# A change to a kernel

A Trainium2 kernel in Tile. Each change is traced through the code before it is run; then its result is given, and at the end why.

## The inputs

From the reference program:

~~~python
D_MODEL = 2048
BATCH = 1
SEQ = 512
DEPTH = 1
MIX_WIDTH = D_MODEL
ATTN_WIDTH = MIX_WIDTH // 2
SSM_WIDTH = MIX_WIDTH - ATTN_WIDTH
ATTN_HEAD_DIM = 128
ATTN_HEADS = ATTN_WIDTH // ATTN_HEAD_DIM
MOBA_BLOCK = 256
MOBA_TOPK = 3
Q_CHUNK = 32
SSM_HEAD_DIM = 64
SSM_HEADS = SSM_WIDTH // SSM_HEAD_DIM
SSM_GROUPS = 2
SSM_HEADS_PER_GROUP = SSM_HEADS // SSM_GROUPS
SSM_STATE = 128
SSM_CONV = 4
SSD_CHUNK = 128
XBC_WIDTH = SSM_WIDTH + 2 * SSM_GROUPS * SSM_STATE
IN_COLS = 3 * ATTN_WIDTH + SSM_WIDTH + XBC_WIDTH + SSM_HEADS
SPLIT_POINTS = (ATTN_WIDTH, 2 * ATTN_WIDTH, 3 * ATTN_WIDTH,
                3 * ATTN_WIDTH + SSM_WIDTH, 3 * ATTN_WIDTH + SSM_WIDTH + XBC_WIDTH)
D_FF = 5632
FFN_CONV = 3
EPS = 1e-6
kernel_name = "hymba_moba_ssd_convglu"
_drawn_inputs = setup_inputs
def setup_inputs(seed: int = 0) -> dict:
    key = jax.random.key(seed)
    ks = jax.random.split(key, 17)
    def nrm(k, shape, scale):
        return jax.random.normal(k, shape, jnp.float32) * scale
    x = nrm(ks[0], (BATCH, SEQ, D_MODEL), 1.0)
    norm1_w = 1.0 + nrm(ks[1], (DEPTH, D_MODEL), 0.02)
    w_in = nrm(ks[2], (DEPTH, D_MODEL, IN_COLS), D_MODEL ** -0.5)
    q_norm_w = 1.0 + nrm(ks[3], (DEPTH, ATTN_HEAD_DIM), 0.02)
    k_norm_w = 1.0 + nrm(ks[4], (DEPTH, ATTN_HEAD_DIM), 0.02)
    ssm_conv_w = nrm(ks[5], (DEPTH, SSM_CONV, XBC_WIDTH), SSM_CONV ** -0.5)
    ssm_conv_b = nrm(ks[6], (DEPTH, XBC_WIDTH), 0.02)
    dt0 = jnp.exp(jax.random.uniform(ks[7], (DEPTH, SSM_HEADS), jnp.float32,
                                     minval=math.log(1e-3), maxval=math.log(1e-1)))
    dt_bias = dt0 + jnp.log(-jnp.expm1(-dt0))
    a_log = jnp.log(jax.random.uniform(ks[8], (DEPTH, SSM_HEADS), jnp.float32, minval=1.0, maxval=16.0))
    d_skip = 1.0 + nrm(ks[9], (DEPTH, SSM_HEADS), 0.1)
    ssm_norm_w = 1.0 + nrm(ks[10], (DEPTH, SSM_WIDTH), 0.02)
    w_out = nrm(ks[11], (DEPTH, MIX_WIDTH, D_MODEL), MIX_WIDTH ** -0.5)
    norm2_w = 1.0 + nrm(ks[12], (DEPTH, D_MODEL), 0.02)
    w_up = nrm(ks[13], (DEPTH, D_MODEL, 2 * D_FF), D_MODEL ** -0.5)
    ffn_conv_w = nrm(ks[14], (DEPTH, FFN_CONV, 2 * D_FF), FFN_CONV ** -0.5)
    ffn_conv_b = nrm(ks[15], (DEPTH, 2 * D_FF), 0.02)
    w_down = nrm(ks[16], (DEPTH, D_FF, D_MODEL), D_FF ** -0.5)
    return {"x": x, "norm1_w": norm1_w, "w_in": w_in, "q_norm_w": q_norm_w, "k_norm_w": k_norm_w,
            "ssm_conv_w": ssm_conv_w, "ssm_conv_b": ssm_conv_b, "dt_bias": dt_bias, "a_log": a_log,
            "d_skip": d_skip, "ssm_norm_w": ssm_norm_w, "w_out": w_out, "norm2_w": norm2_w,
            "w_up": w_up, "ffn_conv_w": ffn_conv_w, "ffn_conv_b": ffn_conv_b, "w_down": w_down}
def setup_inputs(seed=0):
    import zlib
    import numpy as np
    out = dict(_drawn_inputs(seed))
    spreads = {}
    factors = {'norm1_w': 2.95,
     'q_norm_w': 8.0,
     'k_norm_w': 8.0,
     'ssm_conv_b': 3.015,
     'ssm_norm_w': 4.67,
     'norm2_w': 4.558,
     'ffn_conv_b': 4.542,
     'd_skip': 24.324}
    for name, (base, spread) in spreads.items():
        noise = np.random.default_rng([zlib.crc32(name.encode()), seed]).standard_normal(out[name].shape)
        drawn = base * np.exp(spread * noise) if base else spread * noise
        out[name] = __import__('jax').numpy.asarray(drawn.astype(out[name].dtype))
    for name, factor in factors.items():
        out[name] = (out[name] * factor).astype(out[name].dtype)
    return out
~~~

## The kernel

This version passes the check below. Parts that the changes do not touch are left out, as marked.

~~~python
import math
from contextlib import ExitStack
import concourse.bass as bass
import concourse.tile as tile
from concourse import mybir
from concourse._compat import with_exitstack
import concourse._compat as _compat
def _warn_once_fixed(msg, *args, **kwargs):
    kwargs.pop("level", None)
    pass
_compat.warn_once_per_call_stack = _warn_once_fixed
_compat.log.warn_once_per_call_stack = _warn_once_fixed
try:
    import concourse.bass as _b
    _b.log.warn_once_per_call_stack = _warn_once_fixed
except Exception:
    pass
F32 = mybir.dt.float32
F32R = mybir.dt.float32r
BF = mybir.dt.bfloat16
AF = mybir.ActivationFunctionType
OP = mybir.AluOpType
AX = mybir.AxisListType
D = 2048
S = 512
NK = D // 128
DH = 128
NH = 8
FF = 5632
NF = FF // 128
EPS = 1e-6
W_OFF, X_OFF, F_OFF = 20, 36, 4
HALF = 288
NEG = -1e30
# ... lines 35 to 39 left out
NPC = _n
_PC["fcw"], _PC["fcb"], NPF = 0, 264, 352
OT = [x for j in range(8) for x in (j, j + 8)]
PASSES = [(0, 7), (7, 8), (15, 7)]
KT1, KT3, K11, KT2, K21, K22, KT4 = range(7)
PLACE = [4, 5, 0, 6, 2, 3, 7]
KIND = {"P5": KT1, "P7": KT3, "P1": K11, "P6": KT2, "P2": K21, "P3": K22, "P4": KT4}
def plan():
    L = []
    def fm(c0):
        L.extend(("fm", c0, h) for h in range(2))
    XB = 4096
# ... lines 52 to 54 left out
    def pair(p):
        h = 2 * p
        fm(h * DH), fm(1024 + h * DH), fm(h * DH + DH)
        L.extend(("v", p, k) for k in range(0, NK, 4))
        fm(1024 + h * DH + DH)
# ... lines 60 to 66 left out
OK_ORDER = list(range(8, 16)) + list(range(8))
def layout(x, norm1_w, w_in, q_norm_w, k_norm_w, ssm_conv_w, ssm_conv_b, dt_bias, a_log,
# ... lines 69 to 72 left out
    W = w_in[0].reshape(NK, 128, -1)
    def pack(blk):
        return blk.transpose(1, 0, 2).reshape(128, -1)
# ... lines 76 to 92 left out
    first = [np.concatenate([Wo[OK_ORDER[k:k + 2], :, t] for t in OT[:4]], axis=2) for k in range(0, NK, 2)]
# ... lines 94 to 96 left out
    wu = c(Wu.transpose(4, 3, 0, 2, 1, 5).reshape(-1, 128, 1024))
# ... lines 98 to 100 left out
    pf = np.zeros((128, NPF), x.dtype)
    def put(name, arr, pp=pp):
        pp[:, _PC[name]:_PC[name] + arr.shape[1]] = arr
    put("nw1", norm1_w[0].reshape(16, 128).T)
# ... lines 105 to 116 left out
    def __init__(self, eng, key, clk):
        self.eng, self.key, self.clk = eng, key, clk
# ... lines 119 to 135 left out
    def __getattr__(self, name):
        fn = getattr(self.eng, name)
        def call(out, *args, **kw):
            c = self.clk
            t = c[self.key]
            if c["last"][0] != self.key and self.key != "pe":
                t = max(t, c["last"][1])
            c[self.key] = t + self.cost(name, out, args)
            c["last"] = (self.key, c[self.key])
            return fn(out, *args, **kw)
        return call
@with_exitstack
def body(ctx, tc, xT, wi, wz, wo, wu, wd0, wd1, wd2, pp, pf, outT, dbg={}):
    nc = tc.nc
    clk = {"pe": 0.0, "act": 0.0, "dve": 0.0, "pool": 0.0, "last": ("pe", 0.0)}
    V, A_, T, G = (Paced(e, k, clk) for e, k in
                   ((nc.vector, "dve"), (nc.scalar, "act"), (nc.tensor, "pe"), (nc.gpsimd, "pool")))
    consts = ctx.enter_context(tc.tile_pool(name="consts", bufs=1))
    pstack = ExitStack()
    psum = pstack.enter_context(tc.tile_pool(name="psum", bufs=4, space=bass.MemoryType.PSUM))
    dram = ctx.enter_context(tc.tile_pool(name="scratch", bufs=1, space=bass.MemoryType.DRAM))
    ab, cw, work = ExitStack(), ExitStack(), ExitStack()
    wpool = ab.enter_context(tc.tile_pool(name="w", bufs=3))
    abp = ab.enter_context(tc.tile_pool(name="ab", bufs=1))
    cpool = cw.enter_context(tc.tile_pool(name="c", bufs=1, side="right"))
    wk = work.enter_context(tc.tile_pool(name="work", bufs=1, side="right"))
    ctx.enter_context(tc.manual_schedule())
    def acc_tile():
        return psum.tile([128, 512], F32, name="acc", bufs=5)
    def sm_tile():
        return psum.tile([128, 512], F32, name="sm", bufs=3)
    RW = 1024
    BEHIND = 2.5
    pieces = []
    raw_q = []
    state = {"dma": 0, "split": 0}
    def add_chunk(src, width, cuts, uses):
        ci = len(raw_q)
        raw_q.append((src, width))
        o = 0
        for w, u in zip(cuts, uses):
            pieces.append((ci, o, w, u))
            o += w
    raws, his, ready = {}, {}, {}
    def issue_dma(upto):
        while state["dma"] <= min(upto, len(raw_q) - 1):
            ci = state["dma"]
            src, width = raw_q[ci]
            r = wpool.tile([128, RW], F32, name="raw")
            if ci == 0:
                nc.sync.dma_start(r[:, :512], src[:, :512])
                nc.sync.dma_start(r[:, 512:width], src[:, 512:])
            else:
                nc.sync.dma_start(r[:, :width], src)
            raws[ci] = r
            state["dma"] += 1
    def issue_split(upto):
        while state["split"] <= min(upto, len(pieces) - 1):
# ... lines 194 to 196 left out
            h, l = (wpool.tile([128, 640], F32R, name=n)[:, W_OFF:] for n in ("hi", "lo"))
# ... lines 198 to 208 left out
    def dump(n, ap):
        if n in dbg:
            nc.sync.dma_start(dbg[n], ap)
    A, B = ([abp.tile([128, S + 64], F32R, name="%s%d" % (n, k))[:, X_OFF:X_OFF + S] for k in range(NK)]
            for n in "AB")
    C = [cpool.tile([128, S], F32, name=f"C{k}") for k in range(NK)]
    par = consts.tile([128, NPC], F32, name="par")
    identf = consts.tile([128, 128], F32, name="identf")
    identb = consts.tile([128, 128], BF, name="identb")
    tri = consts.tile([128, 128], F32, name="tri")
    ones = consts.tile([128, 128], F32, name="ones")
    maskb = consts.tile([128, 256], BF, name="maskb")
    rbc = consts.tile([128, S], F32, name="rbc")
    rstd = consts.tile([128, 4], F32, name="rstd")
    epsms = consts.tile([128, 4], F32, name="epsms")
    nhalf = consts.tile([128, 8], F32, name="nhalf")
    ebase = consts.tile([128, 1], F32, name="ebase")
    ea_log = consts.tile([128, 16], F32, name="ea_log")
    def pc(name, i=0, n=1):
        o = _PC[name] + i
        return (p2["par"] if name[0] == "f" else par)[:, o:o + n]
    def make_consts():
# ... lines 231 to 242 left out
        V.memset(maskb[:, 128:], NEG)
    def stat_mm(ssq, p=None):
        p = sm_tile() if p is None else p
        for t in range(4):
            T.matmul(p[:, t:t + 1], ssq[:, t * 128:(t + 1) * 128], ones[:, 0:1], start=True, stop=True)
        V.tensor_scalar(rstd, p[:, 0:4], 1.0 / D, EPS, op0=OP.mult, op1=OP.add)
    def stat_bc(p=None):
        p = sm_tile() if p is None else p
        for t in range(4):
            T.transpose(p[:, t * 128:(t + 1) * 128], rstd[:, t:t + 1].to_broadcast([128, 128]), identf)
        A_.activation(rbc, p, AF.Copy)
    def g_norm1(ssq):
        yield
        stat_mm(ssq)
        V.tensor_scalar(epsms, rstd, EPS, None, op0=OP.mult)
        G.tensor_tensor(rstd, rstd, nhalf[:, 0:4], op=OP.pow)
        G.tensor_tensor(ea_log, ebase.to_broadcast([128, 16]), pc("alog", 0, 16), op=OP.pow)
        yield
        stat_bc()
        st["n1"] = True
    def tmp():
        return wk.tile([128, 516], F32, name="t", bufs=5)
    u_t = wk.tile([128, 516], F32, name="u")
    st = {}
    gens = []
    def spawn(g, urgent=False):
        step([g, 0.0, urgent, 0])
    def step(e):
# ... lines 271 to 286 left out
        elif say == "later":
            e[2] = False
    def advance(force=False):
        for e in list(gens):
            e[3] += 1
            ready_ = clk["pe"] >= e[1]
            if force or (e[2] and (ready_ or e[3] > 1)) or \
                    (ready_ and max(clk["act"], clk["dve"]) < clk["pe"] + BEHIND):
                step(e)
    locks = set()
    def lock(n):
        while n in locks:
            yield
        locks.add(n)
    def ssm_group(g):
        return dict(xs=wk.tile([128, 4, 512], F32, name="xs"),
                    Bf=wk.tile([128, S], F32, name="Bf"), Bt=wk.tile([128, 4, 128], F32, name="Bt"),
                    Cf=wk.tile([128, S], F32, name="Cf"), sz=wk.tile([128, 4, 512], F32, name="sz"))
# ... lines 305 to 326 left out
    dtr = wk.tile([128, 4, 16], F32, name="dtr")
    loga = wk.tile([128, 4, 16], F32, name="loga")
    def g_dt():
# ... lines 330 to 332 left out
        xde = wk.tile([128, 512], F32, name="xde")
        na, e, s, s2, q = (xde[:, i * 64:(i + 1) * 64] for i in range(5))
# ... lines 335 to 338 left out
        V.tensor_scalar(s, e, 2.0, None, op0=OP.add)
        V.reciprocal(s, s)
        V.tensor_tensor(s, e, s, op=OP.mult)
        V.tensor_tensor(s2, s, s, op=OP.mult)
# ... lines 343 to 345 left out
        V.scalar_tensor_tensor(q, q, 1.0, s, op0=OP.add, op1=OP.mult)
        V.tensor_scalar(d, d, 0.0, None, op0=OP.max)
        V.scalar_tensor_tensor(d, q, 2.0, d, op0=OP.mult, op1=OP.add)
# ... lines 349 to 351 left out
    def g_ssm(g, sg):
# ... lines 353 to 355 left out
        acs = wk.tile([128, 4, 8], F32, name="acs")
        ex = wk.tile([128, 3, 4, 8], F32, name="ex")
        la = wk.tile([128, 4, 8], F32, name="la")
# ... lines 359 to 367 left out
        V.tensor_tensor(fl(1), fl(2), fl(0), op=OP.subtract)
        A_.activation(ex, ex, AF.Exp)
        h = wk.tile([128, 512], F32, name="h")
        yield
        pr = sm_tile()
        T.transpose(pr[:32, :128], acs.rearrange("p a b -> p (a b)"), identf)
        row = wk.tile([32, 128], F32, name="row")
        V.tensor_copy(row, pr[:32, :128])
        drow = dram.tile([4, 8, 128], F32, name="drow%d" % g)
# ... lines 377 to 386 left out
        for c in range(4):
            cs = slice(c * 128, (c + 1) * 128)
            E = [wk.tile([128, 4, 128], F32, name="E", bufs=2) for _ in range(2)]
# ... lines 390 to 399 left out
            xdt = wk.tile([128, 512], F32, name="xdt")
            xde = wk.tile([128, 512], F32, name="xde")
# ... lines 402 to 412 left out
            y = wk.tile([128, 512], F32, name="y")
# ... lines 414 to 432 left out
            ss = wk.tile([128, 1], F32, name="ss", bufs=2)
# ... lines 434 to 446 left out
    def g_q(acc, hd):
        qh = wk.tile([128, S], F32R, name="qh", bufs=2)
        ql = wk.tile([128, S], F32R, name="ql", bufs=2)
        A_.activation(qh, acc, AF.Copy, scale=pc("qw"))
# ... lines 451 to 455 left out
        scq = wk.tile([128, 4], F32, name="scq", bufs=3)
# ... lines 457 to 463 left out
    def g_head(acc, hd):
        kt = wk.tile([128, S], F32, name="kt")
        A_.activation(kt, acc, AF.Copy, scale=pc("kw"))
# ... lines 467 to 469 left out
        rk = wk.tile([128, 4], F32, name="rk", bufs=2)
# ... lines 471 to 480 left out
        kh = wk.tile([128, S], F32R, name="kh")
        kl = wk.tile([128, S], F32R, name="kl")
        V.tensor_tensor(kt, kt, p, op=OP.mult)
        A_.activation(kh, kt, AF.Copy)
        V.tensor_tensor(kl, kt, kh.bitcast(F32), op=OP.subtract)
        qh, ql = hd["q"]
        for half in range(2):
# ... lines 488 to 490 left out
            Pt = [wk.tile([128, 512], F32, name="P", bufs=2) for _ in range(nb_)]
            def pv(i):
                return Pt[i][:, :w] if half else Pt[0][:, i * 256:(i + 1) * 256]
            ps = [sm_tile() for _ in range(nb_)]
            def sv(i):
                return ps[i][:, :w] if half else ps[0][:, i * 256:(i + 1) * 256]
            mx = wk.tile([128, 2], F32, name="mx", bufs=2)
            sm = wk.tile([128, 2], F32, name="sum", bufs=2)
            nb = wk.tile([128, 2], F32, name="nb", bufs=2)
# ... lines 500 to 522 left out
            ph = wk.tile([128, 4, 256], F32R, name="PTh")
            pl = wk.tile([128, 4, 256], F32R, name="PTl")
# ... lines 525 to 547 left out
        st["head%d" % hd["i"]] = True
    def mm3(out, ah, al, bh, bl, first, last):
        T.matmul(out, ah, bh, start=first, stop=False)
        T.matmul(out, ah, bl, start=False, stop=False)
        T.matmul(out, al, bh, start=False, stop=last)
    def fm_uses(R, k0, nks, nk_tot, box, done):
        uses = []
        for nk in nks:
            def use(h, l, k0=k0, nk=nk):
                if k0 == 0:
                    box["acc"] = acc_tile()
                for kk in range(nk):
                    k = k0 + kk
                    rh, rl = R(k)
                    mm3(box["acc"], h[:, kk * 128:(kk + 1) * 128], l[:, kk * 128:(kk + 1) * 128], rh, rl,
                        k == 0, k == nk_tot - 1)
                if k0 + nk == nk_tot:
                    done(box["acc"])
# ... lines 566 to 568 left out
    def wide_use(R, k, box, done, pre=None):
        def use(h, l):
            if pre is not None:
                pre(k)
            if k == 0:
                box["acc"] = [acc_tile() for _ in range(4)]
            rh, rl = R(k)
            for t in range(4):
                ts_ = slice(t * 128, (t + 1) * 128)
                mm3(box["acc"][t], h[:, ts_], l[:, ts_], rh, rl, k == 0, k == NK - 1)
                if k == NK - 1:
                    done(t, box["acc"][t])
        return use
    def tok_use(k0, nk, cols, box, done):
        pitch = HALF if cols == 264 else cols
        def use(h, l):
# ... lines 585 to 600 left out
    XR = lambda k: (A[k], B[k])
    ssq_box = {}
    def load_x(k):
        t = tmp()[:, :S]
        nc.sync.dma_start(t, xT[k])
        ssq_box[k] = t
    def prep_x(k):
        t = ssq_box[k]
        A_.activation(A[k], t, AF.Copy, scale=pc("nw1", k))
        V.scalar_tensor_tensor(B[k], t, pc("nw1", k), A[k].bitcast(F32), op0=OP.mult, op1=OP.subtract)
    def sq_x(k):
        t = ssq_box.pop(k)
        if k == 0:
            ssq_box["s"] = wk.tile([128, S], F32, name="y")
            A_.activation(ssq_box["s"], t, AF.Square)
        else:
            A_.activation(t, t, AF.Square)
            V.tensor_tensor(ssq_box["s"], ssq_box["s"], t, op=OP.add)
    sgs = {}
    ii = [0, 0]
    def next_src(kind):
        j = 1 if kind == "z0" else 0
        src = (wz if j else wi)[ii[j]]
        ii[j] += 1
        return src
    def add_fm(done):
        box = {}
        for h in range(2):
            add_chunk(next_src("fm"), 1024, [512, 512], fm_uses(XR, 8 * h, [4, 4], NK, box, done))
    def conv_done(g, kind, ci, fi=0):
        def done(acc):
            if g not in sgs:
                sgs[g] = ssm_group(g)
            spawn(g_conv(acc, ci, sgs[g], kind, fi), True)
        return done
    def wide(done, srcs, R, pre=None, tok=False):
        box = {}
        for k in range(0, NK, 2):
            mk = (lambda kk: tok_use(kk, 1, 512, box, done)) if tok else \
                 (lambda kk: wide_use(R, kk, box, done, pre))
            add_chunk(srcs(k), 1024, [512, 512], [mk(k), mk(k + 1)])
    def first_pre(k):
        if k + 4 < NK:
            load_x(k + 4)
        if k + 3 < NK:
            prep_x(k + 3)
            sq_x(k + 3)
        if k == NK - 2:
            spawn(g_norm1(ssq_box["s"]), True)
    first_acc = {}
    def g_first():
        while "n1" not in st:
            yield
        for t in range(4):
            spawn(g_conv(first_acc[t], t, sgs[0], "xs", t), True)
            yield
            yield
    def done_first(t, acc):
        first_acc[t] = acc
        if t == 3:
            sgs[0] = ssm_group(0)
            spawn(g_first(), True)
# ... lines 663 to 681 left out
        box = {}
        for k in range(0, NK, 2):
            add_chunk(next_src("z0"), 528, [528], [tok_use(k, 2, 264, box, z0_done(half))])
    def add_pair(p):
        pr = {}
# ... lines 687 to 690 left out
        box, vb = {}, {}
        def v_done(t, acc):
            if t == 0:
                vb["v"] = (wk.tile([128, 4, 256], F32R, name="vh"), wk.tile([128, 4, 256], F32R, name="vl"))
            vh, vl = vb["v"]
            A_.activation(vh[:, t, :], acc[:, :256], AF.Copy, scale=rstd[:, t:t + 1])
            V.scalar_tensor_tensor(vl[:, t, :], acc[:, :256], rstd[:, t:t + 1], vh[:, t, :].bitcast(F32),
                                   op0=OP.mult, op1=OP.subtract)
            if t == 3:
                pr["v"] = vb["v"]
# ... lines 701 to 710 left out
    def z1_done(t, acc):
        A_.activation(sgs[1]["sz"][:, t, :], acc, AF.Silu, scale=rstd[:, t:t + 1])
        if t == 3:
            st["sz1"] = True
            spawn(g_ssm(1, sgs[1]))
    wide(z1_done, lambda k: next_src("wide"), XR, tok=True)
    add_pair(2)
    add_pair(3)
    def split_mix(i):
        k = OK_ORDER[i]
        name = "ssm%d" % ((k - 8) // 4) if k >= 8 else "head%d" % k
        while name not in st:
            advance(True)
        dump("mix%d" % k, C[k])
        A_.activation(A[i], C[k], AF.Copy)
        V.tensor_tensor(B[i], C[k], A[i].bitcast(F32), op=OP.subtract)
    p2 = {}
    def phase2():
        while gens:
            advance(True)
        work.close()
        cw.close()
        p2["cmb"] = ctx.enter_context(tc.tile_pool(name="cmb", bufs=1, side="right"))
        p2["kinds"] = [None] * 7
        for t in (KT1, KT3, K11, KT2, K21):
            p2["kinds"][t] = cmb_tile(t)
        p2["pool"] = work.enter_context(tc.tile_pool(name="work2", bufs=1, side="right"))
        p2["ssq"] = rbc
    def cmb_tile(t):
        pool = p2["cmb"] if t < K22 else p2["cmb2"]
        c = pool.tile([128, 4096 + 64], F32R, name="cmb%d" % t)[:, F_OFF:F_OFF + 4096]
        return c.rearrange("p (a b c) -> p a b c", a=2, b=8)
    x2d = [dram.tile([128, S], F32, name="x2d%d" % j) for j in range(NK)]
    xd = dram.tile([128, 8, 2, 256], F32, name="xd")
    xin = {}
    def load_xin(i):
        xin[i] = p2["pool"].tile([128, S], F32, name="xin", bufs=5)
        nc.sync.dma_start(xin[i], xT[OT[i]])
    def sums(E, g, part=None):
        if part != 1:
            E.tensor_tensor(g[:, 4:6, :], g[:, 1:4:2, :], g[:, 0:2, :], op=OP.subtract)
        if part != 0:
            E.tensor_tensor(g[:, 6, :], g[:, 3, :], g[:, 4, :], op=OP.subtract)
            E.tensor_tensor(g[:, 7, :], g[:, 2, :], g[:, 6, :], op=OP.subtract)
    def square(t, i):
        if i == 0:
            A_.activation(p2["ssq"], t, AF.Square)
        else:
            q = p2["pool"].tile([128, S], F32, name="sq")
            A_.activation(q, t, AF.Square)
            V.tensor_tensor(p2["ssq"], p2["ssq"], q, op=OP.add)
    def g_x2(acc, i):
        if "pool" not in p2:
            phase2()
            for n in range(4):
                load_xin(n)
        j = OT[i]
        t = t_ = xin.pop(i)
        V.tensor_tensor(t, acc, t, op=OP.add)
        if i % 2 == 0:
            p2["g%d" % (i // 2)] = p2["pool"].tile([128, 8, 256], F32, name="gx", bufs=2)
        g = p2["g%d" % (i // 2)]
        yield
        dump("x2_%d" % j, t)
        o = 2 * (i % 2)
        A_.activation(g[:, o:o + 2, :].rearrange("p a b -> p (a b)"), t, AF.Copy, scale=pc("nw2", j))
        nc.sync.dma_start(x2d[j], t)
        if i + 4 < NK:
            load_xin(i + 4)
        if i % 2 == 0:
            square(t, i)
            return
        yield
        for n, ts in enumerate(((KT1, K11), (KT2, K21, KT3))):
            sums(V, g, n)
            for t in ts:
                o = p2["kinds"][t][:, :, i // 2, :]
                A_.activation(o[:, 0], g[:, PLACE[t], :], AF.Copy)
                V.tensor_tensor(o[:, 1], g[:, PLACE[t], :], o[:, 0].bitcast(F32), op=OP.subtract)
        nc.sync.dma_start(xd[:, i // 2], g[:, 3:8:4, :])
        square(t_, i)
    last_acc = []
    MR = lambda k: (A[k], B[k])
    out_start = len(pieces)
    wide(lambda t, acc: spawn(g_x2(acc, t)), lambda k: wo[k // 2], MR)
    for i in range(4, NK):
        box = {}
        for h in range(2):
            add_chunk(wo[8 + (i - 4) * 2 + h], 1024, [512, 512],
                      fm_uses(MR, 8 * h, [4, 4], NK, box, lambda acc, i=i: spawn(g_x2(acc, i)) if i < NK - 1 else last_acc.append(acc)))
    load_x(0)
    nc.sync.dma_start(par, pp)
    issue_dma(0)
    for k in range(1, 4):
        load_x(k)
    make_consts()
    A_.activation(nhalf[:, 7:8], nhalf[:, 7:8], AF.Copy)
    warm = psum.tile([128, 512], F32, name="acc", bufs=5)
    for _ in range(10):
        T.matmul(warm[:, :128], ones, ones, start=True, stop=True)
    V.memset(u_t[:, 0:3], 0.0)
    prep_x(0)
# ... lines 813 to 821 left out
    for j in range(NK):
        mix_at.setdefault(j - (3 if j < 14 else 2), []).append(j)
    for i, (ci, o, w, use) in enumerate(pieces):
        issue_dma(ci + 3)
        clk["pe"] = max(clk["pe"], ready.get(i, 0.0))
        use(*his.pop(i))
        issue_split(i + 3)
        for j in mix_at.get(i - out_start, ()):
            split_mix(j)
        advance()
    while gens:
        advance(True)
    ab.close()
    ve, se, pe, po, sy = nc.vector, nc.scalar, nc.tensor, nc.gpsimd, nc.sync
    lp = ctx.enter_context(tc.tile_pool(name="w2", bufs=1, reuse_waits="tile"))
    p2["par"] = lp.tile([128, NPF], F32, name="par2")
    sy.dma_start(p2["par"], pf)
    def side_tile(pool, shape, name, bufs=1):
        return pool.tile([128] + shape, F32, name=name, bufs=bufs)
    groups = []
    up_kinds = p2["kinds"]
    for i in range(NF):
        groups.append(dict(ph="up", i=i, n=8, kinds=up_kinds,
                           src={"11": wu[4 * i], "12": wu[4 * i + 1], "21": wu[4 * i + 2], "22": wu[4 * i + 3]}))
    for p, (f, n) in enumerate(PASSES):
        kinds = [None] * 7
        for m in range(NK // 2):
            w = (wd0, wd1, wd2)[p][m]
            groups.append(dict(ph="down", p=p, m=m, n=n, kinds=kinds,
                               src={"11": w[0], "12": w[1], "21": w[2], "22": w[3]}))
    items, pos = [], {}
    def put(gi, *names):
        for x in names:
            if 0 <= gi < len(groups):
                pos[gi, x] = len(items)
                items.append((gi, x))
    for gi in range(len(groups) + 1):
        for d, x in ((0, "P5"), (1, "P3"), (0, "P1"), (1, "P4"), (0, "P6"), (0, "P2"), (0, "P7")):
            put(gi - d, x)
    raw, chain, parts = {}, {}, {}
    cols = lambda gi: groups[gi]["n"] * 128
    def load(gi, name):
        if name == "21":
            r = lp.tile([128, 1024], F32, name="rawb", bufs=2)
        else:
            r = lp.tile([128, 1024], F32, name="rawa", bufs=4)
        sy.dma_start(r[:, :cols(gi)], groups[gi]["src"][name[:2]])
        raw[gi, name] = r
    def add(gi, name):
        n = cols(gi)
        if name == "s3":
            r = raw[gi, "21"][:, :n]
            po.tensor_tensor(r, raw[gi, "11"][:, :n], r, op=OP.subtract)
            return
        if name == "s1":
            chain[gi] = lp.tile([128, 1024], F32, name="s", bufs=2)
            ve.tensor_tensor(chain[gi][:, :n], raw[gi, "21"][:, :n], raw.pop((gi, "22"))[:, :n], op=OP.add)
            return
        s_ = chain[gi][:, :n]
        if name == "s2":
            ve.tensor_tensor(s_, s_, raw[gi, "11"][:, :n], op=OP.subtract)
        else:
            ve.tensor_tensor(s_, raw[gi, "12"][:, :n], s_, op=OP.subtract)
    SOURCE = {"P1": "11", "P2": "12", "P4": "22b", "P7": "21"}
    def split(k):
        if k >= len(items):
            return
        gi, x = items[k]
        n = cols(gi)
        src = raw[gi, SOURCE[x]] if x in SOURCE else chain[gi]
        h = lp.tile([128, 1024 + 64], F32R, name="hi2", bufs=3)[:, F_OFF:F_OFF + 1024]
        se.activation(h[:, :n], src[:, :n], AF.Copy)
        parts[k] = (h, src)
    def split_lo(k):
        if k >= len(items):
            return
        n = cols(items[k][0])
        h, src = parts[k]
        l = lp.tile([128, 1024 + 64], F32R, name="lo2", bufs=2)[:, F_OFF:F_OFF + 1024]
        ve.tensor_tensor(l[:, :n], src[:, :n], h[:, :n].bitcast(F32), op=OP.subtract)
        parts[k] = (h, l)
    events, after = {}, {}
    def at(slot, fn, *args, where=events):
        where.setdefault(slot, []).append(lambda: fn(*args))
    for gi in range(len(groups)):
        p5, p1 = pos[gi, "P5"], pos[gi, "P1"]
        p6 = pos[gi, "P6"]
        at(p5 - 8, load, gi, "21"), at(p5 - 8, load, gi, "22")
        at(p1 - 7, load, gi, "11"), at(pos[gi, "P2"] - 7, load, gi, "12"), at(pos[gi, "P4"] - 6, load, gi, "22b")
        if gi:
            at(p5 - 3 if gi > 1 else 1, add, gi, "s1", where=after)
            at(p5 - 3 if gi > 1 else 1, add, gi, "s3", where=after)
        else:
            at(-5, add, gi, "s1"), at(0, add, gi, "s3", where=after)
        at(max(p5 - 1, p6 - 4), add, gi, "s2"), at(pos[gi, "P3"] - 3, add, gi, "s4")
    gd = [dram.tile([128, n, 8, 256], F32, name="gd%d" % p) for p, (f, n) in enumerate(PASSES)]
    lds = []
    b_list = []
    def b_load(k):
        if k >= len(b_list):
            return
        p, t, h = b_list[k]
        m = PASSES[p][1] - 4 if h else 4
        if k < 2:
            ld = side_tile(lp, [4, 256], "acc_s", 2)
        else:
            ld = side_tile(box["pool"], [4, 256], "ld", box["depth"])
        sy.dma_start(ld[:, :m, :], gd[p][:, 4 * h:4 * h + m, PLACE[t], :])
        lds.append(ld)
    def b_split(k):
        p, t, h = b_list[k]
        ph = [g for g in groups if g["ph"] == "down" and g["p"] == p][0]["kinds"]
        m = PASSES[p][1] - 4 if h else 4
        if h == 0:
            ph[t] = cmb_tile(t)
        ld = lds.pop(0)
        hi, lo = (ph[t][:, x, 4 * h:4 * h + m, :] for x in range(2))
        se.activation(hi, ld[:, :m, :], AF.Copy)
        (po if h else ve).tensor_tensor(lo, ld[:, :m, :], hi.bitcast(F32), op=OP.subtract)
    def down_pool():
        up_stack.close()
        box["pool"] = ctx.enter_context(tc.tile_pool(name="down", bufs=1, side="right", reuse_waits="tile"))
        box["depth"] = 6
    for p in range(len(PASSES)):
        g0 = NF + 8 * p
        base = pos[g0 - 1, "P5"]
        slots = [1, 2, 3, 4, 5, 6, 7, 8, 9, 10, 10, 11, 12, 13]
        k0 = len(b_list)
        b_list += [(p, t, h) for t in (KT1, K11, KT2, K21, KT3, K22, KT4) for h in range(2)]
        early = 6
        for q in range(14):
            at(base + slots[q], b_split, k0 + q, where=after)
        for q in range(14):
            at(base - 9 + q if q < early else base + slots[q - (6 if p else 4)] + 1, b_load, k0 + q)
        if p == 0:
            at(base + 19, down_pool, where=after)
    x_ld = []
    def x_load(n):
        if n < 4:
            x_ld.append(side_tile(box["pool"], [4, 256], "ld", 4))
            sy.dma_start(x_ld[n], xd[:, 4 * (n % 2):4 * (n % 2) + 4, n // 2, :])
    def x_split(n):
        t, h = (K22, KT4)[n // 2], n % 2
        if h == 0:
            up_kinds[t] = cmb_tile(t)
        o = up_kinds[t][:, :, 4 * h:4 * h + 4, :]
        se.activation(o[:, 0], x_ld[n], AF.Copy)
        ve.tensor_tensor(o[:, 1], x_ld[n], o[:, 0].bitcast(F32), op=OP.subtract)
        x_load(n + 3)
    for n, slot in enumerate((2, 4, 5, 6)):
        at(slot, x_split, n)
    box = {}
    pds = [[dram.tile([128, 2, S], F32, name="pd%d_%d" % (p, m)) for m in range(8)] for p in range(2)]
    def down_after(g, x):
        X, a = g["X"], g["acc"]
        lo, hi = slice(0, 256), slice(256, 512)
        src, row, half, op = {"P1": (X[:, lo], 0, lo, OP.add), "P6": (X[:, lo], 0, hi, OP.add),
                              "P7": (X[:, lo], 1, hi, OP.add), "P4": (X[:, lo], 1, lo, OP.add),
                              "P5": (X[:, hi], 1, hi, OP.add), "P3": (X[:, hi], 0, hi, OP.add),
                              "P2": (g.get("Y"), 0, lo, OP.add)}[x]
        if x == "P2":
            src = src[:, lo]
        ve.tensor_tensor(a[:, row, half], src, a[:, row, half], op=op)
        if g is groups[-1]:
            done = {"P7": (1, hi), "P3": (0, slice(0, S)), "P4": (1, lo)}.get(x)
            if done:
                sy.dma_start(outT[2 * g["m"] + done[0]][:, done[1]], a[:, done[0], done[1]])
        elif x == "P4":
            m, p = g["m"], g["p"]
            dst = pds[p][m] if p < 2 else outT[2 * m:2 * m + 2].rearrange("t p s -> p t s")
            at(pos[groups.index(g), "P4"] + 1, sy.dma_start, dst, a)
    def up_after(g, x):
        X, i = g["X"], g["i"]
        ug, uv = box["ug%d" % (i % 2)], box["uv%d" % (i % 2)]
        if x in ("P1", "P6", "P5"):
            g[x] = side_tile(box["pool"], [256], "c" + x, 2 if x == "P5" else 1)
            se.activation(g[x], X[:, 256:] if x == "P5" else X[:, :256], AF.Copy)
        elif x == "P2":
            ve.tensor_tensor(ug[:, 2:258], g["Y"][:, :256], g["P1"], op=OP.add)
        elif x == "P7":
            ve.tensor_tensor(uv[:, 258:514], X[:, :256], g["P5"], op=OP.add)
        elif x == "P3":
            ve.tensor_tensor(ug[:, 258:514], X[:, 256:], g["P6"], op=OP.add)
        else:
            ve.tensor_tensor(uv[:, 2:258], X[:, :256], rbc[:, :256], op=OP.mult)
            up_side(i, ug, uv)
    def up_side(i, ug, uv):
        pool = box["pool"]
        tt = {}
        def conv(u, ci, name, n):
            if n == 0:
                tt[name] = side_tile(pool, [S], name)
                se.activation(tt[name], u[:, 2:514], AF.Identity, bias=pc("fcb", ci), scale=pc("fcw", ci * 3 + 2))
            ve.scalar_tensor_tensor(tt[name], u[:, n:n + S], pc("fcw", ci * 3 + n), tt[name],
                                    op0=OP.mult, op1=OP.add)
        def val0():
            conv(uv, NF + i, "tv", 0)
            se.activation(tt["tg"], tt["tg"], AF.Silu)
        def last():
            if i % 2 == 0:
                box["gt"] = side_tile(pool, [8, 256], "gt")
            o = 2 * (i % 2)
            po.tensor_tensor(box["gt"][:, o:o + 2, :].rearrange("p a b -> p (a b)"), tt["tg"], tt["tv"], op=OP.mult)
        def t_sums(n):
            sums(po, box["gt"], n)
            if n:
                pr = i // 2
                p = max(q for q in range(3) if PASSES[q][0] <= pr)
                at(t0 + (11 if i < NF - 1 else 9), sy.dma_start, gd[p][:, pr - PASSES[p][0]], box["gt"])
        t0 = pos[i, "P4"]
        for d, fn in ((0, lambda: ve.tensor_tensor(ug[:, 2:514], ug[:, 2:514], rbc, op=OP.mult)),
                      (1, lambda: ve.tensor_tensor(uv[:, 258:514], uv[:, 258:514], rbc[:, 256:], op=OP.mult)),
                      (3, lambda: conv(ug, i, "tg", 0)), (4, lambda: conv(ug, i, "tg", 1)), (5, val0),
                      (6, lambda: conv(uv, NF + i, "tv", 1)), (6, last)):
            at(t0 + d, fn, where=after)
        if i % 2:
            at(t0 + 7, t_sums, 0, where=after), at(t0 + (10 if i < NF - 1 else 7), t_sums, 1, where=after)
    def down_acc(gi):
        g = groups[gi]
        m, p = g["m"], g["p"]
        if gi < NF + 2:
            a = g["acc"] = side_tile(lp, [2, S], "acc_s", 2)
        else:
            a = g["acc"] = side_tile(box["pool"], [2, S], "acc", 4)
        if p == 0:
            for j in range(2):
                sy.dma_start(a[:, j, :], x2d[2 * m + j])
        else:
            sy.dma_start(a, pds[p - 1][m])
    for gi, g in enumerate(groups):
        if g["ph"] == "down":
            p5 = pos[gi, "P5"]
            at(p5 - 2 if gi == NF else p5 - 5 if gi == NF + 1 else p5 - 2 if gi == NF + 2 else p5 - 6, down_acc, gi,
               where=after)
    up_stack = ExitStack()
    def start_up():
        work.close()
        p2["cmb2"] = ctx.enter_context(tc.tile_pool(name="cmb2", bufs=1, side="right", reuse_waits="tile"))
        box["pool"] = up_stack.enter_context(tc.tile_pool(name="up", bufs=1, side="right", reuse_waits="tile"))
        box["depth"] = 4
        for n in ("ug0", "uv0", "ug1", "uv1"):
            box[n] = box["pool"].tile([128, 516], F32, name=n)
            ve.memset(box[n][:, 0:2], 0.0)
        x_load(0), x_load(1), x_load(2)
    at(2, lambda: stat_mm(p2["ssq"], box["ps"].tile([128, 512], F32, name="y")))
    at(3, lambda: G.tensor_tensor(rstd, rstd, nhalf[:, 0:4], op=OP.pow))
    at(4, lambda: stat_bc(box["ps"].tile([128, 512], F32, name="y")))
    def run(slot, where=events):
        for fn in where.pop(slot, ()):
            fn()
    def step_slot(slot):
        run(slot)
        if slot > -2:
            split_lo(slot + 2)
        run(slot, after)
        split(slot + 3)
    for slot in range(min(events), -3):
        run(slot)
    step_slot(-3)
    split_lo(0)
    spawn(g_x2(last_acc[0], NK - 1))
    while gens:
        advance(True)
    pstack.close()
    box["ps"] = ctx.enter_context(tc.tile_pool(name="psum2", bufs=4, space=bass.MemoryType.PSUM,
                                               reuse_waits="tile"))
    step_slot(-2), step_slot(-1)
    for k, (gi, x) in enumerate(items):
        g = groups[gi]
        if x == "P5":
            g["X"] = box["ps"].tile([128, 512], F32, name="x")
        if x == "P2":
            g["Y"] = box["ps"].tile([128, 512], F32, name="y")
        out = g["Y"][:, :256] if x == "P2" else g["X"][:, 256:] if x in ("P5", "P3") else g["X"][:, :256]
        h, l = parts.pop(k)
        bk = g["kinds"][KIND[x]]
        n = g["n"]
        fresh = x in ("P5", "P2")
        for part in ((range(n - 1), range(n - 1, n)) if k < 2 else (range(n),)):
            for q in part:
                w = h[:, q * 128:(q + 1) * 128]
                pe.matmul(out, w, bk[:, 0, q, :], start=fresh and q == 0, stop=False, skip_group_check=True)
                pe.matmul(out, w, bk[:, 1, q, :], start=False, stop=False, skip_group_check=True)
            for q in part:
                pe.matmul(out, l[:, q * 128:(q + 1) * 128], bk[:, 0, q, :], start=False, stop=q == n - 1,
                          skip_group_check=True)
        if k == 0:
            start_up()
        (up_after if g["ph"] == "up" else down_after)(g, x)
        step_slot(k)
    for slot in sorted(events):
        run(slot)
_DRAM = ["xT", "wi", "wz", "wo", "wu", "wd0", "wd1", "wd2", "pp", "pf"]
def kernel(**inputs):
# ... lines 1116 to 1118 left out
    from concourse.bass_utils import run_bass_kernel_spmd as _run
    nc = _bacc.Bacc("TRN2", target_bir_lowering=False, num_devices=1, dynamic_dma_scratch_size=1024)
    arrays = layout(**{k: _np.asarray(v) for k, v in inputs.items()})
    args = [nc.dram_tensor(n, arrays[n].shape, mybir.dt.from_np(arrays[n].dtype), kind="ExternalInput").ap()
            for n in _DRAM]
    args.append(nc.dram_tensor("outT", (NK, 128, S), F32, kind="ExternalOutput").ap())
# ... lines 1125 to 1130 left out
~~~

## The check

Each version is built for the chip and then run in the instruction-level simulator with its race detector on. The run must end, and the outputs must be finite and agree with the reference within bounds. A version can fail by a data race, a semaphore race, a deadlock, NaN or inf, wrong values, a read of memory that it has not written, or a refusal by the build. The simulator fills memory that was never written with NaN and refuses most reads of bytes that still belong to an earlier tile. Tile gives a tile its slot at its first write; tiles of one tag take their slots in the order in which the code first writes them, while other ready work may be reordered; a deadlock over slots is found when the kernel is built.

## Change 1, to the kernel above

~~~diff
--- before.py
+++ after.py
@@ -777,19 +777,24 @@
         nc.sync.dma_start(x2d[j], t)
         if i + 4 < NK:
             load_xin(i + 4)
+        if i == NK - 6:
+            for n in range(2):
+                first.append(p2["pool"].tile([128, 1024], F32, name="first", bufs=2))
+                nc.sync.dma_start(first[n], wu[n])
         if i % 2 == 0:
             square(t, i)
             return
         yield
-        for n, ts in enumerate(((KT1, K11), (KT2, K21, KT3))):
-            sums(V, g, n)
+        for n, ts in ((2, (K11, K21)), (0, (KT1,)), (1, (KT2, KT3))):
+            if n < 2:
+                sums(V, g, n)
             for t in ts:
                 o = p2["kinds"][t][:, :, i // 2, :]
                 A_.activation(o[:, 0], g[:, PLACE[t], :], AF.Copy)
                 V.tensor_tensor(o[:, 1], g[:, PLACE[t], :], o[:, 0].bitcast(F32), op=OP.subtract)
         nc.sync.dma_start(xd[:, i // 2], g[:, 3:8:4, :])
         square(t_, i)
-    last_acc = []
+    last_acc, first = [], []
     MR = lambda k: (A[k], B[k])
     out_start = len(pieces)
     wide(lambda t, acc: spawn(g_x2(acc, t)), lambda k: wo[k // 2], MR)
@@ -840,6 +845,7 @@
         return pool.tile([128] + shape, F32, name=name, bufs=bufs)
     groups = []
     up_kinds = p2["kinds"]
+    up_n = 8
     for i in range(NF):
         groups.append(dict(ph="up", i=i, n=8, kinds=up_kinds,
                            src={"11": wu[4 * i], "12": wu[4 * i + 1], "21": wu[4 * i + 2], "22": wu[4 * i + 3]}))
@@ -855,9 +861,13 @@
             if 0 <= gi < len(groups):
                 pos[gi, x] = len(items)
                 items.append((gi, x))
-    for gi in range(len(groups) + 1):
-        for d, x in ((0, "P5"), (1, "P3"), (0, "P1"), (1, "P4"), (0, "P6"), (0, "P2"), (0, "P7")):
-            put(gi - d, x)
+    put(0, "P1", "P2", "P5", "P6")
+    put(1, "P1"), put(0, "P7"), put(1, "P5"), put(0, "P3", "P4")
+    for gi in range(1, len(groups)):
+        last = gi == len(groups) - 1
+        put(gi, "P6", "P2", *(("P7", "P3") if last else ("P3", "P7")))
+        put(gi + 1, "P1", "P5")
+        put(gi, "P4")
     raw, chain, parts = {}, {}, {}
     cols = lambda gi: groups[gi]["n"] * 128
     def load(gi, name):
@@ -888,7 +898,7 @@
             return
         gi, x = items[k]
         n = cols(gi)
-        src = raw[gi, SOURCE[x]] if x in SOURCE else chain[gi]
+        src = first[k] if k < 2 else raw[gi, SOURCE[x]] if x in SOURCE else chain[gi]
         h = lp.tile([128, 1024 + 64], F32R, name="hi2", bufs=3)[:, F_OFF:F_OFF + 1024]
         se.activation(h[:, :n], src[:, :n], AF.Copy)
         parts[k] = (h, src)
@@ -897,7 +907,7 @@
             return
         n = cols(items[k][0])
         h, src = parts[k]
-        l = lp.tile([128, 1024 + 64], F32R, name="lo2", bufs=2)[:, F_OFF:F_OFF + 1024]
+        l = lp.tile([128, 1024 + 64], F32R, name="lo2", bufs=3)[:, F_OFF:F_OFF + 1024]
         ve.tensor_tensor(l[:, :n], src[:, :n], h[:, :n].bitcast(F32), op=OP.subtract)
         parts[k] = (h, l)
     events, after = {}, {}
@@ -907,13 +917,15 @@
         p5, p1 = pos[gi, "P5"], pos[gi, "P1"]
         p6 = pos[gi, "P6"]
         at(p5 - 8, load, gi, "21"), at(p5 - 8, load, gi, "22")
-        at(p1 - 7, load, gi, "11"), at(pos[gi, "P2"] - 7, load, gi, "12"), at(pos[gi, "P4"] - 6, load, gi, "22b")
+        at(p1 - 6, load, gi, "11"), at(pos[gi, "P2"] - 7, load, gi, "12"), at(pos[gi, "P4"] - 6, load, gi, "22b")
         if gi:
-            at(p5 - 3 if gi > 1 else 1, add, gi, "s1", where=after)
-            at(p5 - 3 if gi > 1 else 1, add, gi, "s3", where=after)
+            at(p5 - 3, add, gi, "s1", where=after)
+            at(p5 - 3, add, gi, "s3", where=after)
+            at(p5 - 1, add, gi, "s2")
         else:
             at(-5, add, gi, "s1"), at(0, add, gi, "s3", where=after)
-        at(max(p5 - 1, p6 - 4), add, gi, "s2"), at(pos[gi, "P3"] - 3, add, gi, "s4")
+            at(0, add, gi, "s2", where=after)
+        at(pos[gi, "P3"] - 3, add, gi, "s4")
     gd = [dram.tile([128, n, 8, 256], F32, name="gd%d" % p) for p, (f, n) in enumerate(PASSES)]
     lds = []
     b_list = []
@@ -941,24 +953,24 @@
     def down_pool():
         up_stack.close()
         box["pool"] = ctx.enter_context(tc.tile_pool(name="down", bufs=1, side="right", reuse_waits="tile"))
-        box["depth"] = 6
+        box["depth"] = 5
     for p in range(len(PASSES)):
         g0 = NF + 8 * p
-        base = pos[g0 - 1, "P5"]
+        base = pos[g0 - 1, "P1"]
         slots = [1, 2, 3, 4, 5, 6, 7, 8, 9, 10, 10, 11, 12, 13]
         k0 = len(b_list)
-        b_list += [(p, t, h) for t in (KT1, K11, KT2, K21, KT3, K22, KT4) for h in range(2)]
-        early = 6
+        b_list += [(p, t, h) for t in (K11, KT1, KT2, K21, K22, KT3, KT4) for h in range(2)]
+        early = 5
         for q in range(14):
             at(base + slots[q], b_split, k0 + q, where=after)
         for q in range(14):
-            at(base - 9 + q if q < early else base + slots[q - (6 if p else 4)] + 1, b_load, k0 + q)
+            at(base - 6 + q if q < early else base + slots[q - (5 if p else 3)] + 1, b_load, k0 + q)
         if p == 0:
-            at(base + 19, down_pool, where=after)
+            at(base + 17, down_pool, where=after)
     x_ld = []
     def x_load(n):
         if n < 4:
-            x_ld.append(side_tile(box["pool"], [4, 256], "ld", 4))
+            x_ld.append(side_tile(box["pool"], [4, 256], "ld", 3))
             sy.dma_start(x_ld[n], xd[:, 4 * (n % 2):4 * (n % 2) + 4, n // 2, :])
     def x_split(n):
         t, h = (K22, KT4)[n // 2], n % 2
@@ -977,9 +989,9 @@
         lo, hi = slice(0, 256), slice(256, 512)
         src, row, half, op = {"P1": (X[:, lo], 0, lo, OP.add), "P6": (X[:, lo], 0, hi, OP.add),
                               "P7": (X[:, lo], 1, hi, OP.add), "P4": (X[:, lo], 1, lo, OP.add),
-                              "P5": (X[:, hi], 1, hi, OP.add), "P3": (X[:, hi], 0, hi, OP.add),
+                              "P5": (g.get("Z"), 1, hi, OP.add), "P3": (g.get("Z"), 0, hi, OP.add),
                               "P2": (g.get("Y"), 0, lo, OP.add)}[x]
-        if x == "P2":
+        if x in ("P2", "P3", "P5"):
             src = src[:, lo]
         ve.tensor_tensor(a[:, row, half], src, a[:, row, half], op=op)
         if g is groups[-1]:
@@ -991,20 +1003,20 @@
             dst = pds[p][m] if p < 2 else outT[2 * m:2 * m + 2].rearrange("t p s -> p t s")
             at(pos[groups.index(g), "P4"] + 1, sy.dma_start, dst, a)
     def up_after(g, x):
-        X, i = g["X"], g["i"]
+        X, i = g["X"][:, :256], g["i"]
         ug, uv = box["ug%d" % (i % 2)], box["uv%d" % (i % 2)]
         if x in ("P1", "P6", "P5"):
             g[x] = side_tile(box["pool"], [256], "c" + x, 2 if x == "P5" else 1)
-            se.activation(g[x], X[:, 256:] if x == "P5" else X[:, :256], AF.Copy)
+            se.activation(g[x], g["Z"][:, :256] if x == "P5" else X, AF.Copy)
         elif x == "P2":
             ve.tensor_tensor(ug[:, 2:258], g["Y"][:, :256], g["P1"], op=OP.add)
         elif x == "P7":
-            ve.tensor_tensor(uv[:, 258:514], X[:, :256], g["P5"], op=OP.add)
+            ve.tensor_tensor(uv[:, 258:514], X, g["P5"], op=OP.add)
         elif x == "P3":
-            ve.tensor_tensor(ug[:, 258:514], X[:, 256:], g["P6"], op=OP.add)
+            ve.tensor_tensor(ug[:, 258:514], g["Z"][:, :256], g["P6"], op=OP.add)
+            up_side(i, ug, uv)
         else:
-            ve.tensor_tensor(uv[:, 2:258], X[:, :256], rbc[:, :256], op=OP.mult)
-            up_side(i, ug, uv)
+            ve.tensor_tensor(uv[:, 2:258], X, rbc[:, :256], op=OP.mult)
     def up_side(i, ug, uv):
         pool = box["pool"]
         tt = {}
@@ -1027,15 +1039,15 @@
             if n:
                 pr = i // 2
                 p = max(q for q in range(3) if PASSES[q][0] <= pr)
-                at(t0 + (11 if i < NF - 1 else 9), sy.dma_start, gd[p][:, pr - PASSES[p][0]], box["gt"])
-        t0 = pos[i, "P4"]
-        for d, fn in ((0, lambda: ve.tensor_tensor(ug[:, 2:514], ug[:, 2:514], rbc, op=OP.mult)),
-                      (1, lambda: ve.tensor_tensor(uv[:, 258:514], uv[:, 258:514], rbc[:, 256:], op=OP.mult)),
-                      (3, lambda: conv(ug, i, "tg", 0)), (4, lambda: conv(ug, i, "tg", 1)), (5, val0),
-                      (6, lambda: conv(uv, NF + i, "tv", 1)), (6, last)):
-            at(t0 + d, fn, where=after)
+                at(t0 + (13 if i < NF - 1 else 11), sy.dma_start, gd[p][:, pr - PASSES[p][0]], box["gt"])
+        t0 = pos[i, "P3"]
+        for d, fn in ((1, lambda: ve.tensor_tensor(ug[:, 2:514], ug[:, 2:514], rbc, op=OP.mult)),
+                      (3, lambda: ve.tensor_tensor(uv[:, 258:514], uv[:, 258:514], rbc[:, 256:], op=OP.mult)),
+                      (3, lambda: conv(ug, i, "tg", 0)), (5, lambda: conv(ug, i, "tg", 1)), (6, val0),
+                      (8, lambda: conv(uv, NF + i, "tv", 1)), (8, last)):
+            at(t0 + (d if i else d - d // 3), fn, where=after)
         if i % 2:
-            at(t0 + 7, t_sums, 0, where=after), at(t0 + (10 if i < NF - 1 else 7), t_sums, 1, where=after)
+            at(t0 + 9, t_sums, 0, where=after), at(t0 + (11 if i < NF - 1 else 9), t_sums, 1, where=after)
     def down_acc(gi):
         g = groups[gi]
         m, p = g["m"], g["p"]
@@ -1050,61 +1062,68 @@
             sy.dma_start(a, pds[p - 1][m])
     for gi, g in enumerate(groups):
         if g["ph"] == "down":
-            p5 = pos[gi, "P5"]
-            at(p5 - 2 if gi == NF else p5 - 5 if gi == NF + 1 else p5 - 2 if gi == NF + 2 else p5 - 6, down_acc, gi,
-               where=after)
+            p1 = pos[gi, "P1"]
+            at(p1 - 3 if gi == NF or gi == NF + 2 else p1 - 6, down_acc, gi, where=after)
     up_stack = ExitStack()
     def start_up():
         work.close()
         p2["cmb2"] = ctx.enter_context(tc.tile_pool(name="cmb2", bufs=1, side="right", reuse_waits="tile"))
         box["pool"] = up_stack.enter_context(tc.tile_pool(name="up", bufs=1, side="right", reuse_waits="tile"))
-        box["depth"] = 4
+        box["depth"] = 3
         for n in ("ug0", "uv0", "ug1", "uv1"):
             box[n] = box["pool"].tile([128, 516], F32, name=n)
             ve.memset(box[n][:, 0:2], 0.0)
         x_load(0), x_load(1), x_load(2)
-    at(2, lambda: stat_mm(p2["ssq"], box["ps"].tile([128, 512], F32, name="y")))
+    at(2, lambda: stat_mm(p2["ssq"], box["ps"].tile([128, 512], F32, name="y", bufs=2)))
     at(3, lambda: G.tensor_tensor(rstd, rstd, nhalf[:, 0:4], op=OP.pow))
-    at(4, lambda: stat_bc(box["ps"].tile([128, 512], F32, name="y")))
+    at(4, lambda: stat_bc(box["ps"].tile([128, 512], F32, name="y", bufs=2)))
     def run(slot, where=events):
         for fn in where.pop(slot, ()):
             fn()
     def step_slot(slot):
         run(slot)
-        if slot > -2:
+        if slot > 0:
             split_lo(slot + 2)
         run(slot, after)
         split(slot + 3)
     for slot in range(min(events), -3):
         run(slot)
-    step_slot(-3)
-    split_lo(0)
+    step_slot(-3), step_slot(-2), step_slot(-1)
+    split_lo(0), split_lo(1), split_lo(2)
     spawn(g_x2(last_acc[0], NK - 1))
     while gens:
         advance(True)
     pstack.close()
-    box["ps"] = ctx.enter_context(tc.tile_pool(name="psum2", bufs=4, space=bass.MemoryType.PSUM,
+    box["ps"] = ctx.enter_context(tc.tile_pool(name="psum2", bufs=3, space=bass.MemoryType.PSUM,
                                                reuse_waits="tile"))
-    step_slot(-2), step_slot(-1)
+    def product(k, part):
+        gi, x = items[k]
+        g = groups[gi]
+        if part[0] == 0:
+            if x == "P1":
+                g["X"] = box["ps"].tile([128, 512], F32, name="x")
+            if x == "P5":
+                g["Z"] = box["ps"].tile([128, 512], F32, name="z")
+            if x == "P2":
+                g["Y"] = box["ps"].tile([128, 512], F32, name="y", bufs=2)
+        out = g[{"P2": "Y", "P5": "Z", "P3": "Z"}.get(x, "X")][:, :256]
+        h, l = parts[k]
+        bk = g["kinds"][KIND[x]]
+        n = g["n"]
+        fresh = x in ("P1", "P2", "P5")
+        for q in part:
+            w = h[:, q * 128:(q + 1) * 128]
+            pe.matmul(out, w, bk[:, 0, q, :], start=fresh and q == 0, stop=False, skip_group_check=True)
+            pe.matmul(out, w, bk[:, 1, q, :], start=False, stop=False, skip_group_check=True)
+        for q in part:
+            pe.matmul(out, l[:, q * 128:(q + 1) * 128], bk[:, 0, q, :], start=False, stop=q == n - 1,
+                      skip_group_check=True)
+    n0 = up_n - 1
+    product(0, range(n0)), product(1, range(n0))
     for k, (gi, x) in enumerate(items):
         g = groups[gi]
-        if x == "P5":
-            g["X"] = box["ps"].tile([128, 512], F32, name="x")
-        if x == "P2":
-            g["Y"] = box["ps"].tile([128, 512], F32, name="y")
-        out = g["Y"][:, :256] if x == "P2" else g["X"][:, 256:] if x in ("P5", "P3") else g["X"][:, :256]
-        h, l = parts.pop(k)
-        bk = g["kinds"][KIND[x]]
-        n = g["n"]
-        fresh = x in ("P5", "P2")
-        for part in ((range(n - 1), range(n - 1, n)) if k < 2 else (range(n),)):
-            for q in part:
-                w = h[:, q * 128:(q + 1) * 128]
-                pe.matmul(out, w, bk[:, 0, q, :], start=fresh and q == 0, stop=False, skip_group_check=True)
-                pe.matmul(out, w, bk[:, 1, q, :], start=False, stop=False, skip_group_check=True)
-            for q in part:
-                pe.matmul(out, l[:, q * 128:(q + 1) * 128], bk[:, 0, q, :], start=False, stop=q == n - 1,
-                          skip_group_check=True)
+        product(k, range(n0, up_n) if k < 2 else range(g["n"]))
+        parts.pop(k)
         if k == 0:
             start_up()
         (up_after if g["ph"] == "up" else down_after)(g, x)
~~~

### Trace

1. Hunks in order.
- `g_x2`: at i = 10 two `first` tiles [128,1024] F32 (work2) take `wu[0]`, `wu[1]`; the kind splits are reordered around `sums`.
- `last_acc, first = [], []`; `up_n = 8`.
- Item order rewritten; `split` takes `first[k]` for k < 2; `lo2` goes from 2 to 3 buffers.
- `11` load moves to p1-6; `s1`, `s3`, `s2` slots change.
- `down_pool` depth 5, `b_list` order, `base` on P1, new load slots; x `ld` bufs 3.
- `down_after`, `up_after`: new PSUM tile Z for P5 and P3; `up_side` hangs on P3.
- `up_side`, `down_acc` slots; PSUM pool x 3, z 3, y 2; `split_lo` start; `product` issues items 0 and 1 partly ahead.

2. Item positions by hand. Group 0: P1 0, P2 1, P5 2, P6 3, P7 5, P3 7, P4 8. Group 1: P1 4, P5 6, P6 9, P2 10, P3 11, P7 12, P4 15. From g = 2, with b = 7g: P1 b-1, P5 b, P6 b+2, P2 b+3, P3 b+4, P7 b+5, P4 b+8. Group 67 ends P7 b+4, P3 b+5, P4 b+6. Each group has seven products.

3. Does the g_x2 reorder read unset rows? `PLACE` gives K11 row 0 and K21 row 2, both activation outputs written before `yield` for the even and odd i. KT1 is row 4, written by part 0; KT2 row 6 and KT3 row 5 are read after part 1. `xd` takes rows 3 and 7, after both sums. Settled.

4. Are `first` bytes right? Item 0 is P1, source "11" = `wu[0]`; item 1 is P2, "12" = `wu[1]`. Both DMAs are traced at i = 10, before `split(0)` at slot -3. `split_lo(0), split_lo(1)` are the last readers and precede `work.close()` in `start_up` at k = 0.

5. Does the chain keep each value until it is split? Group 0: `s1` at -5, `split(2)` at -1, `split_lo(2)`, then s3 and s2 in slot 0's after list, then `split(3)` for P6. `split_lo(3)` is in slot 1, s4 in slot 4, `split(7)` in slot 4. Steady: s1 b-3, split P5 b-3, lo b-2, s2 b-1, split P6 b-1, lo b, s4 b+1, split P3 b+1, lo b+2. The next chain tile but one starts long after. P7's split (b+2) follows s3 (b-3). Group 1 has s1 at 3, s2 at 5, P6's split at 6, s4 at 8: also in order.

6. `hi2`, `lo2`: hi k+3 is written in slot k after product k, reusing hi k. Lo 0 to 2 are written before the loop; slot 0 writes none; slot 1 writes lo 3 over lo 0, and later lo k+2 over lo k-1, already consumed. Three buffers suffice.

7. `rawa`, four slots. Steady order: 22 at b-8, 11 at b-7, previous 22b at b-5, 12 at b-4. The replaced tiles end at: 22 b-3 (needed b-1), 11 b-1 (needed b), 22b lo at b+6 (needed b+9), 12 b+1 (needed b+3). Start: 22_0, 11_0, 12_0 at -6; 22_1, 11_1 at -2 (22_0 was read at -5); 22b_0 at 2 (11_0 was read last by s2 in slot 0); 12_1 at 10-7 = 3. But 12_0's last reader, s4, is in slot 4. Is that a cycle? The load waits on the sync queue. s4 needs 12_0, loaded at -6, and the DVE chain. DVE work ahead of it uses loads 21_1 and 22_1 from -2 and x loads from slot 2 or before; the next `rawa` load is 22_2 at slot 6. Nothing that s4 needs lies behind 12_1, so the queue only waits; other ready work can run. `rawb`: 21_2 at 6, after P7_0's lo at 3.

8. PSUM: 3 + 3 + 2 = 8 banks. X starts at P1 with `start`, P6, P7 and P4 accumulate; Z starts at P5 and P3 adds. Each tile has its own bank, which X and Z need here, since P1 and P5 both use `start` and a first matmul clears the written bits of the whole bank. Items 0 and 1 split: `range(7)` starts with q = 0, then `range(7, 8)` has no start and makes no new tile, stop at q = 7. At most two X and two Z are live. y: Y_0, the statistics at slot 2, the broadcast at 4 after Y_0's read at k = 1.

9. Do products see all kinds? K11, K21 and KT1 are finished by the i = 15 generator, drained before `product(0, ...)`. K22 is split at slots 2 and 4, P3_0 is at 7; KT4 at 5 and 6, P4_0 at 8. `x_load(3)` reuses the first of three `ld` slots after its split has been traced.

10. up_side. Slots from t0 = P3: ug scale t0+1; uv upper scale t0+3, after P7 at t0+1; `val0` t0+6, after P4 at t0+4; last t0+8. The next tg begins t0+10. gt: sums at t0+9 and t0+11, store t0+13, next gt t0+15. For i = 0, `d - d // 3` gives 1, 2, 2, 4, 4, 6, 6: val0 at 11, P4 at 8, rbc at 4. Last at 13, i = 1's first tg at 14. The values P1, P5, P6 kept for P2, P7, P3 are read before their buffers come round.

11. Down switch, base 300. K11 replaced at 301 (P1_43 at 300), KT1 303 (301), KT2 305 (303), K21 307 (304), K22 309 (305), KT3 310 (306), KT4 312 (309). New uses: P1 307, P5 308, P6 310, P2 311, P3 312, P7 313, P4 316; each follows both halves' splits. `ld` with 3: loads of q = 2, 3, 4 at 296 to 298, q = 5 at 304 after split 2 at 303; the others follow likewise. `acc_s` is reused at 304, after 301. The last up store is at 316, `down_pool` at 317, and group 46's acc at 318 uses the new pool. For p = 1, 5 loads ahead fit depth 5; q = 5 loads at base+2 after split 0 at base+1.

12. `down_after`: P3 and P5 slice Z, P2 slices Y; others use X lower. The last group's P7 store has row 1 upper complete, the P3 store row 0 complete, P4 the rest.

13. Space. Up phase: `lo2` adds 4352 bytes and `ld` gives back 4096, net 256. Phase-2 time adds 8192: w 27648, A/B 73728, cmb 83200, work2 36864, sum 221440 plus constants. The partition is 229376, less 1024 set as scratch, 228352; about 6900 remain for constants. The printed ones other than par come to about 4544, leaving some 2368. NPC is in left-out lines, so the total cannot be closed. Up phase by the same count: cmb 83200, cmb2 33280, up 36928 (plus 64 of padding), lp 68480: 221952, leaving about 6400 for constants, some 1856 for par. The old build fitted with 256 less.

14. Weighing. No hard fault was met. The riskiest new access is 12_1's load traced one slot before s4's read of 12_0; it closes because s4 needs no later sync DMA. Then space, which depends on the unseen NPC. Forecast: the build succeeds and the outputs agree.

Verdict before the run: it passes the check (chance of passing: 75 in 100).

### Result

The version passed the check.

## Why change 1 passed

A near version deadlocked:

~~~text
DeadlockException: Deadlock detected!
Tile tg_7665 (needed by I-7666, InstActivation from kernel.py::1026) is waiting for a slot of tag 'tg' (without tag= or offset=, a tile's tag is its name) of pool 'up' (bufs=1); all of that tag's slots are held by tg_7525.
Tile rawa_7762 (needed by I-7763, InstDMACopy from kernel.py::878) is waiting for a slot of tag 'rawa' (without tag= or offset=, a tile's tag is its name) of pool 'w2' (bufs=4); all of that tag's slots are held by rawa_7520, rawa_7623, rawa_7660, rawa_7729.
If the tiles on a line above must be live at the same time, raise bufs= for their tag or give some of them another tag.
  line 1144, in kernel: with _tile.TileContext(nc) as tc:
~~~

From that version to this one:

~~~diff
--- before.py
+++ after.py
@@ -1046,5 +1046,5 @@
                       (3, lambda: conv(ug, i, "tg", 0)), (5, lambda: conv(ug, i, "tg", 1)), (6, val0),
                       (8, lambda: conv(uv, NF + i, "tv", 1)), (8, last)):
-            at(t0 + d, fn, where=after)
+            at(t0 + (d if i else d - d // 3), fn, where=after)
         if i % 2:
             at(t0 + 9, t_sums, 0, where=after), at(t0 + (11 if i < NF - 1 else 9), t_sums, 1, where=after)
~~~

The tightest place is tag `tg`, one buffer in pool `up`. Group 0's P3 is item 7 and group 1's is item 11, four slots apart; from group 1 on, the up groups' P3s are seven apart. Group 1's first write of `tg`, the activation in `conv(ug, i, "tg", 0)`, is traced at 11 + 3 = 14. The tile before it is released only after its last reader, the Pool multiply in `last`.

`at(t0 + (d if i else d - d // 3), fn, where=after)` gives group 0 the slots 8, 9, 9, 11, 11, 13, 13, so `last` is traced at 13. With the near version's `at(t0 + d, ...)` it comes at 15, after the new tile is asked for. The message reports this wait: `tg_7665`, needed by activation I-7666, with the only slot held by `tg_7525`. The closing link is likely the vector queue: group 1's `scalar_tensor_tensor` on the new `tg` precedes group 0's last `tv` step, which the multiply needs. The `rawa_7762` wait is likely a consequence.

Steadily, `last` at t0+8 precedes the next `tg` at t0+10. The deciding rule, a one-buffer tag needing its old tile's last reader not to depend on the new tile's write or on anything queued behind it, comes from the code and the message.

On a chip. No chip run of this version is shown, and a pass in the simulator leaves that open.

The trace in hindsight. The forecast was right. Step 10 decided it: "Last at 13, i = 1's first tg at 14" is exactly the one-slot margin whose loss deadlocked the near version. Step 14 ranked 12_1's load as riskiest instead; in step 7 that load need not depend on 12_0, since 22_1 is last read by s1, also traced in slot 3. Step 7's "other ready work can run" was a guess, and step 13 rested on NPC, whose value is left out. The pass settles that the space fits and that 12_1's load does not block the build.

To carry over. When a software pipeline's item order changes, recount the irregular first groups separately: for each one-buffer tag, the old tile's last reader must not need the next group's first write or work queued behind that write, in these groups too and not only in the steady spacing.
